# A change to a kernel

A Trainium2 kernel in raw Bass. Each change is traced through the code before it is run; then its result is given, and at the end why.

## The inputs

From the reference program:

~~~python
D_MODEL = 1024
BATCH = 1
SEQ = 256
DEPTH = 2
DEC_BATCH = 8
DEC_SEQ = 4
PAST_LEN = 1024
PAGE_SIZE = 128
HEAD_DIM = 64
N_HEADS_A = D_MODEL // (2 * HEAD_DIM)
N_HEADS_B = D_MODEL // (2 * HEAD_DIM)
W_A = N_HEADS_A * HEAD_DIM
W_B = N_HEADS_B * HEAD_DIM
MIX_WIDTH = W_A + W_B
SPLITS = (W_A, 2 * W_A, 3 * W_A, 3 * W_A + W_B, 3 * W_A + 2 * W_B)
DILATED_BRANCHES = ((128, 1), (512, 4), (2048, 16))
MAX_WINDOW = 2048
Q_BLOCK = 128
D_FF = 2816
N_EXPERTS = 8
TOP_K = 2
D_FF_EXPERT = 3584
N_DENSE = (DEPTH + 1) // 2
N_MOE = DEPTH // 2
DEEPNORM_ALPHA = (2 * DEPTH) ** 0.25
DEEPNORM_BETA = (8 * DEPTH) ** -0.25
SB_BIAS_INIT = -7.0
LN_EPS = 1e-5
RMS_EPS = 1e-6
kernel_name = 'hybrid_dilated_stickbreaking_decode_step'
~~~

The reference program's inputs, by name, type and shape:

~~~text
x_prompt: float32 [1, 256, 1024]
x_sample: float32 [8, 4, 1024]
cache_sb_k: float32 [2, 80, 128, 8, 64]
cache_sb_v: float32 [2, 80, 128, 8, 64]
cache_swa_k: float32 [2, 8, 1024, 8, 64]
cache_swa_v: float32 [2, 8, 1024, 8, 64]
page_table: int32 [8, 8]
w_in: float32 [2, 1024, 3072]
sb_bias: float32 [2, 8]
g_mix_a: float32 [2, 512]
g_mix_b: float32 [2, 512]
w_o: float32 [2, 1024, 1024]
ln_mix_g: float32 [2, 1024]
ln_mix_b: float32 [2, 1024]
ln_ffn_g: float32 [2, 1024]
ln_ffn_b: float32 [2, 1024]
w_gate: float32 [1, 1024, 2816]
w_up: float32 [1, 1024, 2816]
w_down: float32 [1, 2816, 1024]
w_router: float32 [1, 1024, 8]
we_gate: float32 [1, 8, 1024, 3584]
we_up: float32 [1, 8, 1024, 3584]
we_down: float32 [1, 8, 3584, 1024]
~~~

## The kernel

This version passes the check below. Parts that the changes do not touch are left out, as marked.

~~~python
from contextlib import ExitStack
import numpy as np
import concourse.bass as bass
from concourse import mybir
F32 = mybir.dt.float32
I32 = mybir.dt.int32
ALU = mybir.AluOpType
ACT = mybir.ActivationFunctionType
AX = mybir.AxisListType.X
P = 128
D = 1024
KD = D // P
SEQ, NS, DEC = 256, 8, 4
LAYERS = 2
HEADS, HD = 8, 64
HP = HEADS // 2
WID = HEADS * HD
PAST, PAGE = 1024, 128
PAGES = PAST // PAGE
SAMPLE = NS * DEC
# ... lines 21 to 27 left out
NSLOT = 7
# ... lines 29 to 37 left out
SWA_TILES = 5
SWA_KEYS = SWA_TILES * P
KTILES = PAGES + SWA_TILES
GSEQ = P // SAMPLE
GROUPS = NS // GSEQ
SCALE = HD ** -0.5
# ... lines 44 to 48 left out
def position_tables():
# ... lines 50 to 73 left out
    tabs = {
# ... lines 75 to 87 left out
        "block_first": np.broadcast_to(np.array([BT * k for _, k in BLOCK_LIST])[None, :, None], (P, BLOCKS, EXPERTS)),
# ... lines 89 to 93 left out
    return {n: np.ascontiguousarray(a, np.float32) for n, a in tabs.items()}
class Steps:
    def __init__(self, eng, sem):
        self.eng, self.sem, self.n, self.base = eng, sem, 0, None
    def value(self):
        return self.n if self.base is None else self.base + self.n
# ... lines 100 to 117 left out
KEY_UNITS = [("far", None)] + [x for s in range(GSEQ) for x in (("near", s), ("half", s, 0), ("half", s, 1))]
VALUE_UNITS = [(1, j) for j in range(PAGES)] + [(0, c) for c in range(SWA_TILES)]
NU = len(KEY_UNITS)
UNITS = 4 * NU
POSITIONS = 9
HEAD_PLACES = {"score": [(0, 1), (0, 3), (0, 6), (0, 9), (0, 12), (1, 8), (1, 11), (2, 7)] +
               [(2, 10), (2, 12), (3, 1), (3, 3), (3, 5), (3, 7), (3, 9), (3, 11)],
# ... lines 125 to 139 stand in the diff
            steps += [("new_keys", g), ("take_scores", g)]
        else:
# ... lines 142 to 148 stand in the diff
HEAD_ORDER = [(1, h) for h in range(HEADS)] + [(0, h) for h in range(HEADS)]
UNITS_OF = {"key": 4, "probs": 1}
UNIT_AT, ATT_UNITS = {}, 0
# ... lines 152 to 157 stand in the diff
LOADS_OF += [PAGES // 2 if m else DEC if c == SWA_TILES - 1 else 1 for _ in range(GROUPS) for m, c in VALUE_UNITS]
def unit_landed(L, n):
    same = range(2 * NU) if n < 2 * NU else range(2 * NU, UNITS)
    return 16 * sum(LOADS_OF[x] * (L + (x <= n)) for x in same if x % POSITIONS == n % POSITIONS)
STAGES = -(-MOE_CHUNKS // 2)
MOE_STEPS = [(pair, pos, p) for pair in PAIRS for p in range(STAGES) for pos in pair]
def blocks_of(pos):
    return [b for b, (q, _) in enumerate(BLOCK_LIST) if q == pos]
def chunks_of(p):
    return [c for c in (2 * p, 2 * p + 1) if c < MOE_CHUNKS]
def expert_order():
    n = len(MOE_STEPS)
    after_first, mid, end = ([[] for _ in range(n + 2)] for _ in range(3))
    early = blocks_of(PAIRS[0][0])
    steps = [("pick", early[0]), ("gather", early[0]), ("turn", early[0])]
    for b in early[1:]:
        after_first[0] += [("pick", b), ("gather", b), ("turn", b)]
    for b in blocks_of(PAIRS[0][1]):
        after_first[0] += [("pick", b)]
        mid[0] += [("gather", b)]
        end[0] += [("turn", b)]
    per = 2 * STAGES
    for i, (heavy, light) in enumerate(PAIRS):
        if i:
            for k, b in enumerate(blocks_of(heavy) + blocks_of(light)):
# ... lines 183 to 185 left out
                end[at] += [("turn", b)]
        places = [x[per * i + per - 1 + y] for y in range(2) for x in (mid, end)]
        for place, b in zip(places, blocks_of(heavy)):
            place += [("scatter", b, t) for t in range(T)]
        places[len(blocks_of(heavy))] += [("scatter", b, t) for b in blocks_of(light) for t in range(T)]
    for at, (_, pos, p) in enumerate(MOE_STEPS):
        mine = blocks_of(pos)
        for x, b in enumerate(mine):
# ... lines 194 to 209 left out
    at, n = {}, 0
    for step in MOE_ORDER:
        if step[0] in kinds:
# ... lines 213 to 223 left out
for _step, _u in PB_AT.items():
    for _x in range(PAIR_BANK[_step[0]]):
# ... lines 226 to 229 left out
    return next((x for x in reversed(order[:order.index(step)]) if same(x)), None)
LOADS = [(at, what, c) for at, (_, _, p) in enumerate(MOE_STEPS) for what in "gud" for c in chunks_of(p)]
STEP_LOADS = 3 * MOE_CHUNKS
LOAD_AT = {x: n for n, x in enumerate(LOADS)}
SPILL_LOADS = [(p, what, c) for p in range(STAGES) for what in "gud" for c in chunks_of(p)]
def hybrid_decode_step(nc, ins, outs):
    y_p, y_s, sbk_p, sbv_p, sbk_s, sbv_s, swk_p, swv_p, swk_s, swv_s = outs
    ctx = ExitStack()
    with ctx:
# ... lines 239 to 242 left out
        ring = sb("ring", [P, NSLOT * SLOT])
# ... lines 244 to 268 left out
        def bank(b, n=1):
            return psum[:, b * CH:(b + n) * CH]
        xTv = xT[:, :].rearrange("p (k t) -> p k t", k=KD)
        kv = kv_or_h[:, 0:T * 4 * WID].rearrange("p (t g f) -> p t g f", t=T, g=4)
# ... lines 273 to 276 left out
        probs = xT[:, 0:PAST + SAMPLE]
        keeps = xT[:, PAST + SAMPLE:2 * (PAST + SAMPLE) + 1]
        own_o = keeps[:, 0:2 * WID].rearrange("p (m d) -> p m d", m=2)
        att = []
        for L in range(LAYERS):
# ... lines 282 to 289 left out
            att.append(dict(
                units=[x.rearrange("p (a b) -> p a b", b=WID) for x in places],
# ... lines 292 to 338 left out
        tp_full, tp_free = sem("transposes_done"), sem("transposes_copied")
        proj_done, proj_free = sem("projections_done"), sem("projections_copied")
        scored, masked, expd, prob_ready = sem("scored"), sem("masked"), sem("exponentials"), sem("probs_ready")
        pv_done, o_copied = sem("pv_done"), sem("o_copied")
        key_unit_in = [sem(f"key_unit_in{a}") for a in range(POSITIONS)]
        value_unit_in = [sem(f"value_unit_in{a}") for a in range(POSITIONS)]
        value_used = sem("value_used")
        qblk_ready = sem("qblk_ready")
        d_scored, sb_exped, swa_taken = sem("dec_scored"), sem("sb_exponentials"), sem("swa_scores_taken")
# ... lines 348 to 355 left out
        stored_kv, stored_win, stored_y, shifted = sem("stored_kv"), sem("stored_window"), sem("stored_y"), sem("shifted")
# ... lines 357 to 364 left out
        act_step, dve_step, dve_tail = sem("act_step"), sem("dve_step"), sem("dve_tail")
        tp_at = {}
        u = 0
        for L in range(LAYERS):
            for name, n in ((("x", 6),) if L == 0 else ()) + (("k", 6), ("att", ATT_UNITS),
# ... lines 370 to 376 stand in the diff
        used = [None] * NSLOT
        def chunk(key, slot, src, shape_k, freed):
            loads[slot] += 1
            stream.append((key, slot, src, shape_k, used[slot], loads[slot]))
            used[slot] = freed
        for L in range(LAYERS):
# ... lines 383 to 389 left out
            for c in range(2):
                chunk((L, "wo", c), WO_SLOTS[L][c], w_o[:, :, c * CH:(c + 1) * CH], KD,
                      (wo_done, 2 * T * L + 2 * (T - 1) + c + 1))
            if L == 0:
                n = 0
                wg, wu = (ins[w][0].rearrange("(k p) f -> p k f", p=P) for w in ("w_gate", "w_up"))
                for c, m in DENSE_CHUNKS:
                    for b, w in enumerate((wg, wu)):
# ... lines 398 to 405 left out
        loaded_at = {key: (slot, 16 * n) for key, slot, _, _, _, n in stream}
# ... lines 407 to 428 left out
        def page_numbers(eng, where):
            return [eng.value_load(pages[0:1, x:x + 1], min_val=0, max_val=ins["cache_sb_k"].shape[1] - 1) for x in where]
        def load_pages(eng, L, dst, name, loaded, numbers):
            cache = ins[name][L].rearrange("b n h d -> b n (h d)")
            for j, page in enumerate(numbers):
                eng.dma_start(dst[:, j, :], cache[bass.ds(page, 1), :, :].rearrange("o p f -> (o p) f"))\
                   .then_inc(loaded, 16)
        def window_rows(L, name, g, kind):
            rows = ins[name][L, GSEQ * g:GSEQ * (g + 1)].rearrange("s n h d -> s n (h d)")
            if kind == "near":
                return rows[:, SPARSE:PAST, :].rearrange("s (p c) f -> p c s f", c=SWA_TILES - 1)
            return rows[:, 0:SPARSE, :].rearrange("s (a b) f -> a b s f", b=16)
        def load_far(eng, L, dst, name, g, loaded):
            for b in range(DEC):
                eng.dma_start(dst[32 * b:32 * b + 32, :, :], window_rows(L, name, g, "far")[:, b]).then_inc(loaded, 16)
        def position_free(eng, L, n):
            if n < POSITIONS:
                slot = att[L]["slots"][n]
                if slot in PROJ_SLOTS[L]:
                    eng.wait_ge(*projection_used(L, slot))
                elif L:
                    eng.wait_ge(down_done, DOWN_WHOLE + T)
            elif n - POSITIONS < 2 * NU:
                g, k = divmod(n - POSITIONS, NU)
                eng.wait_ge(tp_full, tp_at[L, "att"] + UNIT_AT["key", g, k] + 4)
            else:
                eng.wait_ge(value_used, 2 * NU * L + n - POSITIONS - 2 * NU + 1)
        block = ctx.enter_context(nc.Block())
        @block.sync
        def _(sp):
            def tab(dst, name):
                sp.dma_start(dst, ins[name]).then_inc(tables_in, 16)
# ... lines 461 to 464 left out
            def load(n):
                key, slot, src, k, freed, _ = stream[n]
                if freed:
                    sp.wait_ge(*freed)
                w = src.shape[-1] if k == KD else None
                dst = slot_view(slot, k)
                dst = dst[:, :, 0:w] if k == KD else dst[:, 0:src.shape[1], :]
                sp.dma_start(dst, src).then_inc(w_loaded[slot], 16)
            names = {key: n for n, (key, *_) in enumerate(stream)}
            for n in range(6):
                load(n)
            sp.dma_start(pages[:, :], ins["page_table"].rearrange("(o a) b -> o (a b)", o=1)).then_inc(tables_in, 16)
            for a, name in enumerate(("distance", "ln_branches", "strict_mask")):
# ... lines 478 to 482 left out
            tab(g_mix[:, :, :], "g_mix_cols")
            tab(sb_bias[:, :, :], "sb_bias_all")
            tab(row_head[:, :], "row_head")
            for L in range(LAYERS):
                if L == 1:
# ... lines 488 to 500 stand in the diff
                    elif what[0] == "near":
# ... lines 502 to 509 stand in the diff
                sp.wait_ge(d_o, OUTS * (L + 1))
                sp.wait_ge(tp_full, tp_at[L, "merge"])
                for a, name in enumerate(("ln_mix_g", "ln_mix_b")):
                    sp.dma_start(ln_gb[:, a, :], ins[name][L].partition_broadcast(P)).then_inc(ln_in, 16)
                if L == 0:
                    first = names[L, "g", 0]
                    for n in range(first, names[L, "d", 0]):
                        load(n)
                    sp.wait_ge(ln_done, 2 * T * L + T)
                    for a, name in enumerate(("ln_ffn_g", "ln_ffn_b")):
                        sp.dma_start(ln_gb[:, a, :], ins[name][L].partition_broadcast(P)).then_inc(ln_in, 16)
                    for n in range(names[L, "d", 0], names[L, "d", 0] + len(DENSE_CHUNKS)):
                        load(n)
            def weights_of(what, c, e):
                if what == "d":
                    return wed[bass.ds(e, 1), :, FPC * c:FPC * (c + 1), :].rearrange("o p k f -> (o p) k f")
                return we["gu".index(what)][bass.ds(e, 1), :, :, c * CH:(c + 1) * CH].rearrange("o p k f -> (o p) k f")
            def expert_load(n, e):
# ... lines 528 to 531 left out
                else:
                    before_at, before_what, _ = LOADS[n - NSLOT]
# ... lines 534 to 536 left out
                    else:
                        sp.wait_ge(e_gu, GU_AT["GU"["gu".index(before_what)], before_at, last] + 1)
                sp.dma_start(slot_view(s, FPC if what == "d" else KD), weights_of(what, c, e)).then_inc(w_loaded[s], 16)
            def spill_load(n, e, i):
                p, what, c = SPILL_LOADS[n]
                s = ring_slot(n)
                if n >= NSLOT:
                    q, before_what, _ = SPILL_LOADS[n - NSLOT]
                    if before_what == "d":
                        sp.wait_ge(o_down, STAGES * i + (q + 1))
                    else:
                        sp.wait_ge(o_gu, 2 * STAGES * i + (2 * q + 1 + "gu".index(before_what)))
                sp.dma_start(slot_view(s, FPC if what == "d" else KD), weights_of(what, c, e)).then_inc(w_loaded[s], 16)
            sp.wait_ge(masked, 2 * HEADS * LAYERS)
            for dst, name in ((earlier, "earlier"), (ones, "ones"), (slot_number, "slot_number"),
# ... lines 552 to 554 left out
                sp.dma_start(dst, ins[name]).then_inc(router_in, 16)
# ... lines 556 to 559 left out
            first = next(n for n, (at, _, _) in enumerate(LOADS) if at == 1)
# ... lines 561 to 566 left out
            for pair in PAIRS:
                e = {pos: planned(1 + pos) if pos else 0 for pos in pair}
                for n in range(first, len(LOADS)):
# ... lines 570 to 579 left out
            for t, dst in enumerate((y_p[0, 0:P, :], y_p[0, P:SEQ, :], y_s.rearrange("b t d -> (b t) d"))):
                sp.wait_ge(ln_done, 2 * T * LAYERS - T + t + 1)
                sp.dma_start(dst, x_tok[0:ROWS[t], t, :]).then_inc(stored_y, 16)
            sp.wait_ge(stored_y, 16 * T)
        @block.gpsimd
        def _(pool):
            copies = [(src[L].rearrange("b n h d -> b (n h d)"), dst[L].rearrange("b n h d -> b (n h d)"), b)
                      for L in range(LAYERS)
                      for src, dst in ((ins["cache_swa_k"], swk_s), (ins["cache_swa_v"], swv_s)) for b in range(NS)]
            def shift(done, value):
                src, dst, b = copies.pop(0)
                n = (PAST - DEC) * WID
                pool.wait_ge(done, value)
                pool.dma_start(dst[b, 0:n].rearrange("(a c) -> a c", a=240),
                               src[b, DEC * WID:PAST * WID].rearrange("(a c) -> a c", a=240)).then_inc(shifted, 16)
            for L in range(LAYERS):
                pool.wait_ge(proj_free, PROJ_UNITS * (L + 1))
                if L == 0:
                    pool.wait_ge(tables_in, 16 * 11)
                for g, (prompt, sample) in enumerate(((swk_p, None), (swv_p, None), (sbk_p, sbk_s), (sbv_p, sbv_s))):
                    for t in range(2):
                        pool.dma_start(prompt[L, 0, t * P:(t + 1) * P].rearrange("t h d -> t (h d)"), kv[:, t, g, :])\
                            .then_inc(stored_kv, 16)
# ... lines 603 to 625 stand in the diff
                    for n in range(len(DENSE_CHUNKS)):
                        shift(down_done, n + 1)
                    assert len(copies) == 4
                    for n in range(4):
                        shift(down_done, len(DENSE_CHUNKS) - 1 + n % 2)
            pool.wait_ge(stored_kv, 16 * LAYERS * 10)
            pool.wait_ge(stored_win, 16 * LAYERS * 2 * NS)
            pool.wait_ge(shifted, 16 * LAYERS * 2 * NS)
# ... lines 634 to 642 stand in the diff
                for t, ready in enumerate(src):
                    ready(t)
                    r = ROWS[t]
                    for g in range(2):
                        transpose_unit(u + 2 * t + g, [src_tok[0:r, t, (4 * g + j) * P:(4 * g + j + 1) * P] for j in range(4)],
                                       lambda b: [b[:, j * r:(j + 1) * r] for j in range(4)])
# ... lines 649 to 652 left out
            for L in range(LAYERS):
                pe.wait_ge(tp_free, tp_at[L, "k"])
# ... lines 655 to 673 left out
                for m in range(2):
                    for t in range(T):
                        r = ROWS[t]
                        transpose_unit(tp_at[L, "k"] + T * m + t, [kv[0:r, t, 2 * m, j * P:(j + 1) * P] for j in range(4)],
                                       lambda b: [b[:, j * r:(j + 1) * r] for j in range(4)])
                pe.wait_ge(tp_free, tp_at[L, "att"])
                n0, units, A = 2 * HEADS * L, tp_at[L, "att"], att[L]
                def bank6_free(scores, outputs):
                    if n0 + scores:
                        pe.wait_ge(masked, n0 + scores)
                    if n0 + outputs:
                        pe.wait_ge(o_copied, n0 + outputs)
                def head_scores(n):
# ... lines 687 to 705 stand in the diff
                    pe.matmul(o[:, HD:2 * HD], A["head_pT"][:, P:2 * P], v[0], start=True, stop=False)
                    pe.matmul(o[:, HD:2 * HD], A["head_pT"][:, 2 * P:3 * P], v[1], start=False, stop=True).then_inc(pv_done, 1)
                def keys_scored(g, n):
                    what = KEY_UNITS[n]
                    pe.wait_ge(tp_free, units + UNIT_AT["key", g, n] + 4)
# ... lines 711 to 714 left out
                    stage = A["kstage"][:, 4 * ((NU * g + n) % 2):4 * ((NU * g + n) % 2) + 4, :]
                    m = 1 if what[0] == "half" else 0
                    for s in range(GSEQ) if what[0] == "far" else (what[1],):
                        for a in range(HP):
# ... lines 719 to 724 left out
                            last = pe.matmul(out, A["qblk"][g][:, m, a, s, :], keys, start=s == 0, stop=s == GSEQ - 1)
                    last.then_inc(d_scored, 1)
                def new_keys_scored(g):
# ... lines 728 to 733 left out
                    last.then_inc(d_scored, 1)
                def key_unit(g, n):
                    x = NU * g + n
                    pe.wait_ge(key_unit_in[x % POSITIONS], unit_landed(L, x))
                    src = A["units"][x % POSITIONS]
                    for i in range(4):
                        transpose_unit(units + UNIT_AT["key", g, n] + i, [src[:, i, a * P:(a + 1) * P] for a in range(HP)],
# ... lines 741 to 745 left out
                def turn(g, m):
                    u = units + UNIT_AT["turn", g, m]
                    pe.wait_ge(sb_weights if m else swa_weights, GROUPS * L + g + 1)
                    src = probs if m else A["swa_s"]
# ... lines 750 to 752 left out
                    if m:
                        transpose_unit(u + 2, [probs[:, PAST:PAST + SAMPLE]], lambda b: [b[0:SAMPLE, 0:P]])
                    else:
                        transpose_unit(u + 1, [src[:, 4 * P:5 * P], src[:, SWA_KEYS:SWA_KEYS + SAMPLE]],
                                       lambda b: [b[:, 0:P], b[0:SAMPLE, P:2 * P]])
                def value_unit(g, n):
                    m, c = VALUE_UNITS[n]
                    pT, tiles, vnew = (sb_probT, PAGES, kv[0:SAMPLE, 2, 3, :]) if m else (swa_probT, SWA_TILES, kv[0:SAMPLE, 2, 1, :])
                    if c == 0:
                        pe.wait_ge(tp_free, units + UNIT_AT["turn", g, m] + 2 + m)
                        if m and g:
                            pe.wait_ge(d_ocopied, OUTS * L + 4 * g)
                        elif not m:
# ... lines 766 to 768 left out
                    x = 2 * NU + NU * g + n
                    pe.wait_ge(value_unit_in[x % POSITIONS], unit_landed(L, x))
                    b, v = bank(7 if m else 4), A["units"][x % POSITIONS]
                    for s in range(GSEQ):
# ... lines 773 to 775 left out
                    if c == tiles - 1:
                        for s in range(GSEQ):
# ... lines 778 to 782 left out
                    for m in range(2):
                        pe.matmul(bank(7)[SAMPLE * m:SAMPLE * m + SAMPLE, :], token_of[:, g, :], own_o[:, m, :],
                                  start=True, stop=True).then_inc(d_o, 1)
                for step in ORDER:
                    if step[0] == "score":
# ... lines 788 to 793 stand in the diff
                        keys_scored(step[1], NU - 1)
                        new_keys_scored(step[1])
                    elif step[0] == "turn":
                        turn(step[1], step[2])
                    elif step[0] == "value":
                        value_unit(step[1], step[2])
                    elif step[0] == "select":
# ... lines 801 to 803 left out
                token_to_feature(tp_at[L, "merge"], [lambda t: pe.wait_ge(rms_scaled, T * L + t + 1)] * T)
                pe.wait_ge(tp_free, tp_at[L, "mix"])
                w_o = [arrived(pe, (L, "wo", c)) for c in range(2)]
                for t in range(T):
                    for c, w in enumerate(w_o):
# ... lines 809 to 814 left out
                token_to_feature(tp_at[L, "mix"], [lambda t: pe.wait_ge(ln_done, 2 * T * L + t + 1)] * T)
                pe.wait_ge(tp_free, tp_at[L, "mix"] + 6)
                pe.wait_ge(wo_added, 6 * (L + 1))
                if L == 0:
                    for c, m in DENSE_CHUNKS:
                        wg, wu = arrived(pe, (L, "g", c)), arrived(pe, (L, "u", c))
                        for j in range(m):
# ... lines 822 to 824 left out
                            for a, w in enumerate((wg, wu)):
# ... lines 826 to 847 left out
                    token_to_feature(tp_at[L, "ffn"], [lambda t: pe.wait_ge(ln_done, T + t + 1)] * T)
# ... lines 849 to 902 left out
            for step in MOE_ORDER:
# ... lines 904 to 911 left out
                elif step[0] in "GU":
                    _, at, b = step
                    _, pos, p = MOE_STEPS[at]
                    q = GU_AT[step]
                    if p == 0:
                        pe.wait_ge(pb_act, PB_ACT["turn", b] + 1)
# ... lines 918 to 921 left out
                elif step[0] == "T":
                    _, at, b = step
# ... lines 924 to 926 left out
                elif step[0] == "D":
                    _, at, b = step
# ... lines 929 to 935 left out
                elif step[0] == "scatter":
                    _, b, t = step
# ... lines 938 to 966 left out
                    for t in range(T):
                        for h in range(2):
                            scatter_rows(bank((6, 4, 1)[t] + h), pickT[0], y_sb[0], t, h).then_inc(o_scat, 1)
        @block.scalar
        def _(act):
# ... lines 972 to 984 stand in the diff
                            act.copy(out, src).then_inc(tp_free, 1)
                        else:
                            for j in range(4):
                                last = act.activation(out[:, j, :], src[:, j, :], ACT.Copy, scale=gains(4 * g + j))
                            last.then_inc(tp_free, 1)
            to_feature(0, xTv)
            for L in range(LAYERS):
                for m in range(2):
                    for t in range(T):
                        r = ROWS[t]
                        copy_unit(tp_at[L, "k"] + T * m + t, kT[:, HP * m:HP * m + HP, t * P:t * P + r],
                                  lambda b: b[:, 0:4 * r].rearrange("p (j r) -> p j r", j=4))
                n0, units, A = 2 * HEADS * L, tp_at[L, "att"], att[L]
# ... lines 998 to 1000 left out
                def head_exponentials(n):
                    m, h = HEAD_ORDER[n]
                    head_e, stat = head_es[n % 2], stats[:, n % 2, :]
                    act.wait_ge(masked, n0 + n + 1)
                    if m == 0:
                        for q, cols in enumerate((slice(0, P), slice(P, 3 * P))):
# ... lines 1007 to 1011 left out
                def weight_tiles(pT, first, n):
                    return pT[:, :, first:first + n, :].rearrange("p s j (a x) -> p s (j a) x", a=HP)\
                        .rearrange("p s y x -> p y s x")
                def of_rows(b):
                    return b.rearrange("p (y s x) -> p y s x", s=GSEQ, x=SAMPLE // GSEQ)
                def take_scores(g):
                    act.wait_ge(d_scored, SCORES * L + (NU + 1) * (g + 1))
                    act.activation(probs[:, 0:PAST], bank(2, 2), ACT.Exp, bias=sb_bias_rows[:, L:L + 1], scale=SCALE)\
                        .then_inc(sb_exped, 1)
                def weigh(g):
                    act.wait_ge(sb_new_masked, GROUPS * L + g + 1)
                    act.activation(probs[:, PAST:PAST + SAMPLE], probs[:, PAST:PAST + SAMPLE], ACT.Exp,
# ... lines 1024 to 1026 left out
                for step in ORDER:
                    u = units + UNIT_AT[step]
                    if step[0] == "score":
                        head_exponentials(step[1])
                    elif step[0] == "probs":
                        n = step[1]
                        if n0 + n:
                            act.wait_ge(pv_done, n0 + n)
                        copy_unit(u, head_pT, lambda b: b[:, 0:3 * P])
                    elif step[0] == "key":
                        x = NU * step[1] + step[2]
                        if x >= 2:
                            act.wait_ge(d_scored, SCORES * L + (x - 1) + (x - 2) // NU)
                        for i in range(4):
                            copy_unit(u + i, kstage[:, 4 * (x % 2) + i, :], lambda b: b)
                    elif step[0] == "take_scores":
                        take_scores(step[1])
                    elif step[0] == "weigh":
                        weigh(step[1])
                    elif step[0] == "turn":
                        g, m = step[1:]
                        if g or L:
                            act.wait_ge(d_o, OUTS * L + (2 if g else 0))
                        if m:
                            for a in range(2):
                                copy_unit(u + a, weight_tiles(sb_probT, 4 * a, 4), lambda b: of_rows(b))
                            copy_unit(u + 2, weight_tiles(sb_probT[0:SAMPLE], PAGES, 1), lambda b: of_rows(b[0:SAMPLE, 0:P]))
# ... lines 1054 to 1060 stand in the diff
                    r = ROWS[t]
                    if t == 0:
                        act.wait_ge(o_copied, n0 + 2 * HEADS)
                    if t == 2:
                        act.wait_ge(d_ocopied, OUTS * (L + 1))
                    for m in range(2):
# ... lines 1067 to 1070 left out
                to_feature(tp_at[L, "merge"], qT, lambda k: g_mix[:, L, k:k + 1])
# ... lines 1072 to 1076 left out
                to_feature(tp_at[L, "mix"], xTv)
                if L == 0:
# ... lines 1079 to 1085 left out
                    to_feature(tp_at[L, "ffn"], xTv)
# ... lines 1087 to 1092 left out
            for step in MOE_ORDER:
                if step[0] == "gather":
                    u, b = PB_AT[step], step[1]
                    act.wait_ge(pb_full, u + 1)
                    act.copy(xstage, bank(6 + u % 2)).then_inc(pb_act, 1)
                    act.wait_ge(pb_full, u + 2)
                    act.copy(pickT[b % 8], bank(6 + (u + 1) % 2)[:, 0:TOK]).then_inc(pb_act, 1)
                elif step[0] == "turn":
                    u = PB_AT[step]
                    act.wait_ge(pb_full, u + 1)
                    act.copy(flat(xg[step[1] % 8]), bank(6 + u % 2)).then_inc(pb_act, 1)
                elif step[0] == "G":
# ... lines 1105 to 1107 left out
                    if g >= 2:
                        act.wait_ge(e_used, GU_AT[next(x for x in G_AT if G_AT[x] == g - 2)] + 1)
                    act.activation(gate_r[g % 2][:, 0:n], bank(4 + q % 2)[:, 0:n], ACT.Exp, scale=-1.0).then_inc(e_exp, 1)
                elif step[0] == "T":
# ... lines 1112 to 1116 left out
                    act.copy(flat(hidT[x])[:, 0:n], bank(6 + u % 2)[:, 0:n]).then_inc(pb_act, 1)
                elif step[0] == "D" and MOE_STEPS[step[1]][2] == STAGES - 1:
# ... lines 1119 to 1122 left out
                    act.copy(y_sb[b % 3], bank(Y_BANK[b])).then_inc(y_copied, 1)
            act.wait_ge(plan_ready, 1)
            count = act.value_load(plan[0:1, 0:1], min_val=0, max_val=SPILL)
            with act.Fori(0, SPILL) as i:
                with act.If(i < count):
                    full = FPC - 1 + STAGES
                    act.wait_ge(o_full, full * i + 1)
                    act.copy(xstage, bank(6)).then_inc(o_copied2, 1)
                    act.wait_ge(o_full, full * i + 2)
                    act.copy(pickT[0], bank(7)[:, 0:TOK]).then_inc(o_copied2, 1)
                    act.wait_ge(o_full, full * i + 3)
                    act.copy(flat(xg[0]), bank(6)).then_inc(o_copied2, 1)
                    for p in range(STAGES):
# ... lines 1136 to 1139 left out
                        act.copy(flat(hidT[0])[:, 0:n], bank(6)[:, 0:n]).then_inc(o_copied2, 1)
                    act.wait_ge(o_down, STAGES * i + STAGES)
                    act.copy(y_sb[0], bank(0)).then_inc(o_y, 1)
# ... lines 1143 to 1146 left out
        def _(v):
# ... lines 1148 to 1161 left out
            for L in range(LAYERS):
                unit = PROJ_UNITS * L
                for c in range(6):
                    for n in range(UNITS_Q if c % 3 == 0 else UNITS_KV):
# ... lines 1166 to 1169 left out
                        else:
                            v.wait_ge(proj_done, unit + 1)
                            v.tensor_copy(kv[0:ROWS[n], n, 2 * (c // 3) + c % 3 - 1, :], b[0:ROWS[n], :]).then_inc(proj_free, 1)
# ... lines 1173 to 1184 left out
                for g in range(GROUPS):
                    for m in range(2):
                        for u in range(2):
                            rows = slice(HD * u, HD * u + HD)
                            src = qT[rows, HP * m:HP * m + HP, SEQ + GSEQ * DEC * g:SEQ + GSEQ * DEC * (g + 1)]\
# ... lines 1190 to 1199 left out
                def mask(n):
                    m, h = HEAD_ORDER[n]
                    e, tmp, stat = head_es[n % 2], head_keep[:, 0:3 * P], stats[:, n % 2, :]
                    if n0 + n >= 2:
                        v.wait_ge(pv_done, n0 + n - 1)
# ... lines 1205 to 1210 left out
                    score = v.scalar_tensor_tensor(e, bank(6)[:, 0:384], SCALE,
# ... lines 1212 to 1216 left out
                    else:
                        score.then_inc(masked, 1)
                def head_weights(n):
# ... lines 1220 to 1240 left out
                    cols, _, later = halves[0]
                    st.go(v.tensor_tensor(e[:, cols], e[:, cols], keep[:, later], ALU.mult))
                    cols, _, later = halves[1]
                    v.tensor_tensor(e[:, cols], e[:, cols], keep[:, later], ALU.mult).then_inc(prob_ready, 1)
                def take(n):
                    m, h = HEAD_ORDER[n]
                    v.wait_ge(pv_done, n0 + n + 1)
# ... lines 1248 to 1255 left out
                def take_scores(g):
                    v.wait_ge(d_scored, SCORES * L + (NU + 1) * (g + 1))
                    v.scalar_tensor_tensor(probs[:, PAST:PAST + SAMPLE], bank(5)[:, P + SAMPLE:P + 2 * SAMPLE], SCALE,
# ... lines 1259 to 1264 left out
                def weigh(g):
                    v.wait_ge(sb_exped, 2 * (W + g + 1))
                    e, keep = probs, keeps[:, 0:PAST + SAMPLE]
                    st.go(v.memset(keeps[:, PAST + SAMPLE:], 1.0))
# ... lines 1269 to 1277 left out
                def take_values(g, m):
                    v.wait_ge(d_o, OUTS * L + 4 * g + 2 - m)
                    v.tensor_tensor(own_o[:, m, :].rearrange("p (h d) -> p h d", h=HEADS),
                                    bank(7 if m else 4).rearrange("p (h d) -> p h d", h=HEADS),
                                    own_head[:, :, None].to_broadcast([P, HEADS, HD]), ALU.mult).then_inc(d_ocopied, 1)
                def select(g):
                    for m in range(2):
                        v.wait_ge(d_o, OUTS * L + 4 * g + 3 + m)
                        o = bank(7)[SAMPLE * m:SAMPLE * m + SAMPLE, :]
                        dst = o_or_acc[0:SAMPLE, 2, m * WID:(m + 1) * WID]
                        if g == 0:
                            v.tensor_copy(dst, o).then_inc(d_ocopied, 1)
                        else:
                            v.tensor_tensor(dst, dst, o, ALU.add).then_inc(d_ocopied, 1)
                for step in ORDER:
# ... lines 1293 to 1299 stand in the diff
                    elif step[0] == "weigh":
                        weigh(step[1])
                    elif step[0] == "value" and step[2] == PAGES - 1:
                        take_values(step[1], 1)
                    elif step[0] == "select":
# ... lines 1305 to 1328 left out
                if L == 0:
                    v.wait_ge(stored_kv, 160 * (L + 1))
                    v.wait_ge(stored_win, 16 * 2 * NS * (L + 1))
# ... lines 1332 to 1350 left out
            v.wait_ge(tp_free, tp_at[LAYERS - 1, "mix"])
# ... lines 1352 to 1354 left out
            v.wait_ge(stored_win, 16 * 2 * NS * LAYERS)
# ... lines 1356 to 1390 left out
            tokens, key, pos, cap, extra_blocks, upto, first = (per_expert[:, a, :] for a in range(7))
# ... lines 1392 to 1433 left out
            for step in MOE_ORDER:
# ... lines 1435 to 1438 left out
                elif step[0] == "G":
                    _, at, b = step
# ... lines 1441 to 1446 left out
                elif step[0] == "U":
                    _, at, b = step
# ... lines 1449 to 1452 left out
                elif step[0] == "scatter":
                    _, b, t = step
# ... lines 1455 to 1496 left out
def kernel(**inputs):
# ... lines 1498 to 1512 left out
    outs = [nc.dram_tensor(f"out_{i}", shape, _mybir.dt.float32, kind="ExternalOutput").ap()
# ... lines 1514 to 1517 left out
~~~

## The check

Each version is built for the chip and then run in the instruction-level simulator with its race detector on. The run must end, and the outputs must be finite and agree with the reference within bounds. A version can fail by a data race, a semaphore race, a deadlock, NaN or inf, wrong values, a read of memory that it has not written, or a refusal by the build. The simulator fills memory that was never written with NaN and refuses most reads of bytes that still belong to an earlier tile.

## Change 1, to the kernel above

~~~diff
--- before.py
+++ after.py
@@ -125,15 +125,21 @@
                "probs": [(0, 4), (0, 7), (0, 10), (1, 0), (1, 3), (1, 11), (2, 1), (2, 10)] +
                [(2, 12), (3, 1), (3, 3), (3, 5), (3, 7), (3, 9), (3, 11), (3, 12)]}
 def attention_order():
-    steps = []
+    steps, turned = [], None
     for phase in range(4):
         g = phase % GROUPS
         for n in range(NU):
             if phase == 1 and n == NU - 3:
                 steps += [("turn", 0, 0), ("turn", 0, 1)]
             steps.append(("key", g, n) if phase < 2 else ("value", g, n))
+            if turned is not None:
+                steps.append(("sum", turned))
+                turned = None
             for kind in ("probs", "score"):
-                steps += [(kind, h) for h, at in enumerate(HEAD_PLACES[kind]) if at == (phase, n)]
+                heads = [h for h, at in enumerate(HEAD_PLACES[kind]) if at == (phase, n)]
+                steps += [(kind, h) for h in heads]
+                if kind == "probs" and heads:
+                    turned = heads[0]
             if phase in (1, 2) and n == 0:
                 steps.append(("weigh", phase - 1))
         if phase < 2:
@@ -142,7 +148,7 @@
             if phase == 2:
                 steps += [("turn", 1, 0), ("turn", 1, 1)]
             steps.append(("select", g))
-    return steps
+    return steps + [("sum", turned)]
 ORDER = attention_order()
 def before(kind, step):
     return sum(x[0] == kind for x in ORDER[:ORDER.index(step)])
@@ -152,6 +158,15 @@
 for _step in ORDER:
     UNIT_AT[_step] = ATT_UNITS
     ATT_UNITS += 2 + _step[2] if _step[0] == "turn" else UNITS_OF.get(_step[0], 0)
+TP_BANK = {}
+for _step in ORDER:
+    for _x in range(2 + _step[2] if _step[0] == "turn" else UNITS_OF.get(_step[0], 0)):
+        _u = UNIT_AT[_step] + _x
+        _k = sum(y[0] == "key" for y in ORDER[:ORDER.index(_step)])
+        TP_BANK[_u] = (0, 1, 7)[(4 * _k + _x) % 3] if _step[0] == "key" else None
+for _u in range(ATT_UNITS):
+    if TP_BANK[_u] is None:
+        TP_BANK[_u] = next(b for b in (0, 1) if b != TP_BANK.get(_u - 1))
 SCORES = GROUPS * (NU + 1)
 OUTS = 4 * GROUPS
 LOADS_OF = [{"far": DEC, "near": 1, "half": PAGES // 2}[x[0]] for _ in range(GROUPS) for x in KEY_UNITS]
@@ -370,7 +385,16 @@
                                                               ("merge", 6), ("mix", 6)) + ((("ffn", 6),) if L == 0 else ()):
                 tp_at[L, name] = u
                 u += n
+        tp_bank = []
+        for u0, name in sorted((u0, name) for (_, name), u0 in tp_at.items()):
+            if name == "att":
+                tp_bank += [TP_BANK[x] for x in range(ATT_UNITS)]
+            else:
+                tp_bank += [(0, 1, 7)[x % 3] if name == "k" else x % 2 for x in range(6)]
+        tp_before = [next((y for y in reversed(range(x)) if tp_bank[y] == tp_bank[x]), None) for x in range(len(tp_bank))]
         loads = [0] * NSLOT
+        def tp(u):
+            return bank(tp_bank[u])
         def slot_view(s, k=KD):
             return ring[:, s * SLOT:(s + 1) * SLOT].rearrange("p (k f) -> p k f", k=k)
         stream = []
@@ -488,13 +512,14 @@
                     for c in range(6):
                         load(names[L, "proj", c])
                 sp.wait_ge(tables_in, 16 * 11)
+                held = page_numbers(sp, range(PAGES * GSEQ))
                 for n in range(2 * NU):
                     g, k = divmod(n, NU)
                     what, dst, loaded = KEY_UNITS[k], att[L]["units"][n % POSITIONS], key_unit_in[n % POSITIONS]
                     numbers = []
                     if what[0] == "half":
                         first = PAGES * (GSEQ * g + what[1]) + PAGES // 2 * what[2]
-                        numbers = page_numbers(sp, range(first, first + PAGES // 2))
+                        numbers = page_numbers(sp, range(first, first + PAGES // 2)) if g else held[first:first + PAGES // 2]
                     position_free(sp, L, n)
                     if what[0] == "far":
                         load_far(sp, L, dst, "cache_swa_k", g, loaded)
@@ -502,8 +527,23 @@
                         sp.dma_start(dst, window_rows(L, "cache_swa_k", g, "near")[:, :, what[1], :]).then_inc(loaded, 16)
                     else:
                         load_pages(sp, L, dst, "cache_sb_k", loaded, numbers)
-                sp.wait_ge(d_scored, SCORES * (L + 1))
-                load(names[L, "wo", 0])
+                for n in range(2 * NU, UNITS):
+                    g, k = divmod(n - 2 * NU, NU)
+                    m, c = VALUE_UNITS[k]
+                    dst, loaded = att[L]["units"][n % POSITIONS], value_unit_in[n % POSITIONS]
+                    numbers = []
+                    if m:
+                        numbers = page_numbers(sp, [PAGES * (GSEQ + s) + c for s in range(GSEQ)]) if g else held[c::PAGES]
+                    position_free(sp, L, n)
+                    if m:
+                        load_pages(sp, L, dst, "cache_sb_v", loaded, numbers)
+                    elif c < SWA_TILES - 1:
+                        sp.dma_start(dst, window_rows(L, "cache_swa_v", g, "near")[:, c]).then_inc(loaded, 16)
+                    else:
+                        load_far(sp, L, dst, "cache_swa_v", g, loaded)
+                    if n == 3 * NU:
+                        sp.wait_ge(d_scored, SCORES * (L + 1))
+                        load(names[L, "wo", 0])
                 last = max(n for n in range(UNITS) if n % POSITIONS < 2)
                 sp.wait_ge(value_used, 2 * NU * L + last - 2 * NU + 1)
                 load(names[L, "wo", 1])
@@ -603,23 +643,10 @@
                     if sample is not None:
                         pool.dma_start(sample[L].rearrange("b t h d -> (b t) (h d)"), kv[0:SAMPLE, 2, g, :])\
                             .then_inc(stored_kv, 16)
-                for n in range(2 * NU, UNITS):
-                    g, k = divmod(n - 2 * NU, NU)
-                    m, c = VALUE_UNITS[k]
-                    dst, loaded = att[L]["units"][n % POSITIONS], value_unit_in[n % POSITIONS]
-                    numbers = page_numbers(pool, [PAGES * (GSEQ * g + s) + c for s in range(GSEQ)]) if m else []
-                    position_free(pool, L, n)
-                    if m:
-                        load_pages(pool, L, dst, "cache_sb_v", loaded, numbers)
-                    elif c < SWA_TILES - 1:
-                        pool.dma_start(dst, window_rows(L, "cache_swa_v", g, "near")[:, c]).then_inc(loaded, 16)
-                    else:
-                        load_far(pool, L, dst, "cache_swa_v", g, loaded)
-                    if n == 3 * NU:
-                        for w, out in enumerate((swk_s, swv_s)):
-                            for b in range(NS):
-                                pool.dma_start(out[L, b, PAST - DEC:PAST].rearrange("t h d -> t (h d)"),
-                                               kv[DEC * b:DEC * b + DEC, 2, w, :]).then_inc(stored_win, 16)
+                for w, out in enumerate((swk_s, swv_s)):
+                    for b in range(NS):
+                        pool.dma_start(out[L, b, PAST - DEC:PAST].rearrange("t h d -> t (h d)"),
+                                       kv[DEC * b:DEC * b + DEC, 2, w, :]).then_inc(stored_win, 16)
                 if L == 0:
                     for n in range(DENSE_F):
                         shift(gu_done, 2 * n + 1)
@@ -634,9 +661,9 @@
         @block.tensor
         def _(pe):
             def transpose_unit(u, parts, dst):
-                if u >= 2:
-                    pe.wait_ge(tp_free, u - 1)
-                for o, src in zip(dst(bank(u % 2)), parts):
+                if tp_before[u] is not None:
+                    pe.wait_ge(tp_free, tp_before[u] + 1)
+                for o, src in zip(dst(tp(u)), parts):
                     last = pe.transpose(o, src, ident[0:src.shape[0], 0:src.shape[0]])
                 last.then_inc(tp_full, 1)
             def token_to_feature(u, src):
@@ -687,19 +714,20 @@
                     m, h = HEAD_ORDER[n]
                     rows = slice(HD * (h % 2), HD * (h % 2) + HD)
                     k = HP * m + h // 2
-                    bank6_free(n, before("probs", ("score", n)))
+                    bank6_free(n, before("sum", ("score", n)))
                     b = bank(6)
                     pe.matmul(b[:, 0:P], qT[rows, k, 0:P], kT[rows, k, 0:P], start=True, stop=True)
                     pe.matmul(b[:, P:3 * P], qT[rows, k, P:SEQ], kT[rows, k, 0:SEQ], start=True, stop=True)\
                         .then_inc(scored, 1)
                 def head_values(n):
-                    m, h = HEAD_ORDER[n]
                     u = units + UNIT_AT["probs", n]
                     pe.wait_ge(prob_ready, n0 + n + 1)
                     transpose_unit(u, [A["head_es"][n % 2][:, j * P:(j + 1) * P] for j in range(3)],
                                    lambda b: [b[:, j * P:(j + 1) * P] for j in range(3)])
-                    pe.wait_ge(tp_free, u + 1)
-                    bank6_free(before("score", ("probs", n)), n)
+                def head_sum(n):
+                    m, h = HEAD_ORDER[n]
+                    pe.wait_ge(tp_free, units + UNIT_AT["probs", n] + 1)
+                    bank6_free(before("score", ("sum", n)), n)
                     o = bank(6)[:, 384:512]
                     v = [kv[:, t, 2 * m + 1, h * HD:(h + 1) * HD] for t in range(2)]
                     pe.matmul(o[:, 0:HD], A["head_pT"][:, 0:P], v[0], start=True, stop=True)
@@ -788,6 +816,8 @@
                         head_scores(step[1])
                     elif step[0] == "probs":
                         head_values(step[1])
+                    elif step[0] == "sum":
+                        head_sum(step[1])
                     elif step[0] == "key":
                         key_unit(step[1], step[2])
                     elif step[0] == "new_keys":
@@ -972,13 +1002,13 @@
             st = Steps(act, act_step)
             def copy_unit(u, dst, src):
                 act.wait_ge(tp_full, u + 1)
-                act.copy(dst, src(bank(u % 2))).then_inc(tp_free, 1)
+                act.copy(dst, src(tp(u))).then_inc(tp_free, 1)
             def to_feature(u, dst, gains=None):
                 for t in range(T):
                     r = ROWS[t]
                     for g in range(2):
                         n = u + 2 * t + g
-                        src = bank(n % 2)[:, 0:4 * r].rearrange("p (j r) -> p j r", j=4)
+                        src = tp(n)[:, 0:4 * r].rearrange("p (j r) -> p j r", j=4)
                         out = dst[:, 4 * g:4 * g + 4, t * P:t * P + r]
                         act.wait_ge(tp_full, n + 1)
                         if gains is None:
@@ -1054,7 +1084,7 @@
                         else:
                             copy_unit(u, weight_tiles(swa_probT, 0, 4), lambda b: of_rows(b))
                             act.wait_ge(tp_full, u + 2)
-                            b = bank((u + 1) % 2)
+                            b = tp(u + 1)
                             act.copy(weight_tiles(swa_probT, 4, 1), of_rows(b[:, 0:P]))
                             act.copy(weight_tiles(swa_probT[0:SAMPLE], 5, 1), of_rows(b[0:SAMPLE, P:2 * P])).then_inc(tp_free, 1)
                 for t in range(T):
@@ -1293,7 +1323,7 @@
                     if step[0] == "score":
                         mask(step[1])
                         head_weights(step[1])
-                    elif step[0] == "probs":
+                    elif step[0] == "sum":
                         take(step[1])
                     elif step[0] == "take_scores":
                         take_scores(step[1])
~~~

### Trace

1. The hunks, in order:
- `attention_order`: adds `("sum", h)` steps, one slot after `probs`; the last follows everything.
- `TP_BANK`: key transposes rotate over banks 0, 1, 7; other attention transposes use 0 or 1.
- `tp_bank`, `tp_before`, `tp(u)`: a bank and predecessor per transpose unit; "k" units also use bank 7.
- SP: `held`, 32 page numbers; value-unit loads move here; `wo` 0 loads at n = 39.
- Pool: value loads removed; 16 window stores per layer run at once.
- PE `transpose_unit`: waits on `tp_before`.
- PE `head_scores`, `head_values`, new `head_sum`: `masked`, `o_copied`, `pv_done`, bank 6, `head_pT`.
- PE dispatch of "sum"; Act reads through `tp(u)`; DVE runs `take` at "sum".

2. Constants: GSEQ = 4, GROUPS = 2, NU = 1 + 4·3 = 13, UNITS = 52, and VALUE_UNITS has 8 + 5 = 13 entries. `held` has 32 entries; `held[c::PAGES]` gives c, c+8, c+16, c+24, the old g = 0 indices. For g = 1, `PAGES * (GSEQ + s) + c` equals the old expression. Indices close.

3. Can SP hang? Value n = 26 waits for key unit 17's transposes, and its load was issued earlier. At n = 39 `value_used` must reach 39−9−26+1 = 5, served by units 26 to 30, already loaded. Then `d_scored` must reach 28(L+1), complete at the end of phase 1, before any value work. No cycle. The loads per position still match `unit_landed`: 4 pages, 1 near, 4 far.

4. Are the moved DMAs legal on SP? `load_pages`, `load_far` and the near view are already issued from SP for keys into the same unit buffers, so no new cast or transpose form appears. `pages` is covered by `tables_in`. Up to 32 held numbers plus 4 need registers; the Trainium skill does not give the register count, so a residual build risk stays.

5. Pool: the stores read `kv` after `proj_free` reaches PROJ_UNITS·(L+1). They write the last 4 rows of each window, disjoint from the shifted first 1020 rows. `stored_win` keeps 16 DMAs per layer. Closed.

6. Transpose banks. Key unit sequence 0, 1, 2, 3 takes banks 0, 1, 7, 0; the fourth waits for `tp_free` of the first plus one. Act copies in unit order, so the count identifies the unit. A non-key unit takes a bank other than its predecessor's. `tp_bank` appends 6 entries for each of x, k, merge, mix and ffn, matching their counts, sorted by start.

7. Does bank 7 clash with value outputs? `turn(0, m)` precedes keys (1,10) to (1,12), so the value unit's wait on the turn alone would not cover them. But at "new_keys", PE calls `keys_scored(step[1], NU - 1)`, waiting for `UNIT_AT["key", g, n] + 4`. All key copies are done before phase 2. Closed by that line. Whether the left-out projection lines end with a full `proj_free` wait before "k" uses bank 7 is not shown; bank 6's first head has no wait of its own at L = 0, which fits a full wait there.

8. Kstage: Act copying key x waits for unit x−2 scored. For x = 14 the target is 13 + 12//13 = 13, reached at unit 12. The three-bank rotation does not alter this. Closed.

9. Head ordering. Score 2 is at (0,6), probs 0 at (0,4), sum 0 at (0,5). Middle: probs 7 and score 8 at (2,10), sum 7 at (2,11), score 9 at (2,12). Late: probs 13 at (3,9), sum 13 at (3,10), score 15 at (3,11). `mask(n)` waits `pv_done` ≥ n0+n−1, meaning sum n−2, which precedes score n each time. Sum 14 is at (3,12) before probs 15, so Act's `pv_done` wait for `head_pT` is met. No deadlock.

10. Bank 6: a score waits `o_copied` for every sum before it and `masked` for every score before it; a sum waits `masked` for every score before it and `o_copied` n. At L = 1, score 0 waits both at 16. Closed.

11. The tail of ORDER. `return steps + [("sum", turned)]` places sum 15 after `("select", 1)`. Formerly PE did transpose 15, waited for its copy, ran the PV matmuls, and only then the select matmuls that raise `d_o` last. So `d_o` ≥ 8(L+1) implied that `head_pT` had been written by Act and read for the last time. The Trainium skill says matmuls start and complete in program order, so that implication was sound.

12. Who relies on it? SP: `sp.wait_ge(d_o, OUTS * (L + 1))`, `sp.wait_ge(tp_full, tp_at[L, "merge"])`, then the `ln_gb` loads and, for L = 0, `load(n)` for all dense gate and up chunks. With the new order the last `d_o` comes from select, before sum 15. `tp_full` at the merge base says transpose 15 reached PSUM; it says nothing of Act's copy into `head_pT` or of the matmuls that read it.

13. Does select reach sum 15 by another route? Its inputs come through DVE's `take_values` and `d_ocopied`; DVE reaches `take(15)` only after `select(1)`. Act's copy of probs 15 is waited for in `head_sum` (`tp_free`, u + 1), also after select. Neither orders the copy or the PV matmuls before the last `d_o`.

14. Do the loads hit `head_pT`? It is reached as `A["head_pT"]`, from the per-layer `att[L]` dictionary beside `units`, `kstage` and `head_es`, and `att[L]["slots"]` ties that dictionary to ring slots. The placement lines are left out. The waits fit a ring layout: `wo` 0 waits for `d_scored`, matching `kstage` (8 × 512 = 4096 elements, the size of an 8 × 512 weight chunk), and `wo` 1 waits for positions 0 and 1. `head_pT` lives through the last head, so it cannot be in either WO slot, and a remaining ring slot is where it would sit. Dense chunks reuse those slots.

15. Does `freed` in `load` protect that slot? It is the previous chunk's release. For a slot whose last weights were projections, that points to a projection-use semaphore, long satisfied; the exact lines are left out. The printed guard against attention use is the `d_o` and `tp_full` pair, which no longer covers `head_pT`. In L = 0, SP can then write a gate or up chunk while Act still writes, or PE still reads, `head_pT`.

16. Weighing. Indices, counts, bank rotation, head order and moved DMAs close. The order gap after the last `d_o` is certain in the printed semaphores; that it is a collision rests on `head_pT` lying in a reloaded ring slot, likely but unseen. A race detector reports such a pair even if timing happens to be kind. Behind it stand register pressure on SP and the unseen projection wait for bank 7. The forecast is a data race between the dense weight load and head 15's `head_pT`.

Verdict before the run: it fails with a data race (chance of passing: 35 in 100).

### Result

The version failed with a data race.

~~~text
RaceCondition: Single-core race (core 0)
WRITE(ring) without proper synchronization with prior op READ(ring) which is PE instruction #1048, but this WRITE is only synchronized with PE instructions through #1047. The current op is SDMA packets on HWDGE queue of SP (qSPDynamicHW) engines 0,1,2,3,4,5,6,7,8,9,10,11,12,13,14,15 (#189 on engine 0).
Prior Instruction I-5713 :  PE Matmult wait:S[o_copied]>=15 out=[dt.float32@psum_set+3456:[[4096, 128], [1, 64]]] in=[dt.float32@kv_or_h_set+960:[[6336, 128], [1, 64]], dt.float32@ring_set+2338:[[28672, 128], [1, 128]]] start_tensor_calc=True stop_tensor_calc=True tile_size=(128, 128) tile_position=(0, 0) 
Current Instruction I-1550 :  SP DMACopy wait:S[projections_done]>=20 out=[dt.float32@ring_set:[[28672, 128], [512, 8], [1, 512]]] in=[dt.float32@in_w_gate_set+1024:[[2816, 128], [360448, 8], [1, 512]]] queue=qSPDynamicHW mode=Copy oob_is_err=True cce_op=AluOpType.bypass single_packet=False ant_dge_precooked=True  update:S[w_loaded0]+=16
~~~

## Trying a fix

Steps 11 to 15 found it. PE #1048, waiting `o_copied` >= 15, is sum 15's first matmul reading `head_pT` at ring+2338. SP's gate load into slot 0 is ordered only through #1047, the last select. SP needs `pv_done` at 16 per layer.

~~~diff
--- before.py
+++ after.py
@@ -549,4 +549,5 @@
                 load(names[L, "wo", 1])
                 sp.wait_ge(d_o, OUTS * (L + 1))
+                sp.wait_ge(pv_done, 2 * HEADS * (L + 1))
                 sp.wait_ge(tp_full, tp_at[L, "merge"])
                 for a, name in enumerate(("ln_mix_g", "ln_mix_b")):
~~~

Sum 15 raises `pv_done` to 16(L+1) after its last read of `head_pT`, and that sum waited for Act's copy, so both accesses precede the loads in either layer. Nothing sum 15 awaits needs these later loads, so no cycle arises; layer 1's increments follow the counted ones on PE. Left-out layer 1 and expert lines may hide a further fault, which is the main risk. Chance of passing: 85 in 100.

The patched version passed the check.

The run confirms that the `pv_done` wait cures the race; the patched version was not run on a chip. It gives up any overlap of SP's following loads, the `ln_mix` ones included, with sum 15. Reading #1047 as the last select rests on order and left-out lines. Sum 15 could instead stand before `("select", 1)`, at the cost of its one-slot gap; no run tested that.

## Why change 1 failed

The rule comes from the code and the skill pages: in this kernel only semaphores order SP's loads against TensorE, so a load must wait for an increment that shows the last read of the bytes it overwrites complete, such as one on that matmul or on a later one. Before the change, head 15's matmuls preceded the last select in PE order, so `d_o` covered them.

Results on a chip could be wrong: the Trainium skill states engines synchronize only through semaphores, so weights may overwrite probabilities still to be read. That was not run on a chip.

The trace in hindsight. The forecast was right. Steps 11 to 13 decided it, and they hold.

Step 14 inferred, with the placement lines left out, that `head_pT` lies in a reloaded ring slot; the message confirms it. Step 15 guessed that the release was a projection semaphore; the message confirms that too. The message names the PE matmul read; the overlap with Act's copy that step 15 also named is not reported.

Step 4's register doubt and step 7's bank 7 doubt stand on lines the patched version keeps, and it passed the build and check, which settles them for the build and the simulator only.

To carry over. When a change moves an engine's last use of a reused buffer behind an instruction whose semaphore another queue waits on, re-check every wait that used that semaphore as proof that the buffer was free.
